# A change to a kernel

A Trainium2 kernel in Tile. Each change is traced through the code before it is run; then its result is given, and at the end why.

## The inputs

From the reference program:

~~~python
D_MODEL = 1024
BATCH = 1
SEQ = 512
DEPTH = 1
GRID_W = 64
CTX_LEN = 256
MIX_WIDTH = D_MODEL
RWKV_WIDTH = MIX_WIDTH // 2
HEAD_SIZE = 64
RWKV_HEADS = RWKV_WIDTH // HEAD_SIZE
FNET_WIDTH = MIX_WIDTH - RWKV_WIDTH
FNET_GROUPS = 8
FNET_GROUP_W = FNET_WIDTH // FNET_GROUPS
DECAY_LORA = 64
ICLR_LORA = 64
GATE_LORA = 128
N_DIR = 2
SHIFT_WIDTH = 3 * RWKV_WIDTH + N_DIR * (DECAY_LORA + ICLR_LORA + GATE_LORA)
IN_WIDTH = SHIFT_WIDTH + FNET_WIDTH
N_EXPERTS = 32
TOP_K = 4
D_FF = D_MODEL
SWIGLU_LIMIT = 7.0
SWIGLU_ALPHA = 1.702
EXPERT_BLOCK = 128
DEEPNORM_ALPHA = (2.0 * DEPTH) ** 0.25
DEEPNORM_BETA = (8.0 * DEPTH) ** -0.25
LN_EPS = 1e-5
GN_EPS = 64e-5
DEPTH_2 = 2
HEAD_DIM = 64
Q_BLOCK = 128
ROPE_THETA = 10000.0
EPS = 1e-6
NSA_HEADS = 8
NSA_KV_GROUPS = 2
NSA_CMP_LEN = 32
NSA_CMP_STRIDE = 16
NSA_CMP_HIDDEN = 128
NSA_SEL_LEN = 64
NSA_SEL_TOPK = 16
NSA_WINDOW = 512
FORCE_SCORE = 1e9
NSA_WIDTH = NSA_HEADS * HEAD_DIM
NSA_KV_WIDTH = NSA_KV_GROUPS * HEAD_DIM
def setup_inputs(seed=0):
    out = dict(first_inputs(seed))
    for name, value in second_inputs(seed + 1).items():
        if name != "x":
            out[name + "_2"] = value
    return out
def setup_inputs(seed=0):
    import zlib
    import numpy as np
    out = dict(_drawn_inputs(seed))
    spreads = {}
    factors = {'c_ctx': 2.88,
     'b_ada': 3.591,
     'w2_decay': 8.0,
     'a0': 3.39,
     'a2_iclr': 3.948,
     'r_k': 7.457,
     'k_k': 5.135,
     'k_a': 5.708,
     'gn_g': 8.0,
     'gn_b': 8.0,
     'b_fno': 8.0,
     'b_router': 8.0,
     'b1': 8.0,
     'b2': 8.0,
     'norm_g_2': 3.075,
     'mem_norm_g_2': 8.0,
     'nsa_q_norm_2': 8.0,
     'nsa_k_norm_2': 8.0,
     'cmp_pe_k_2': 8.0,
     'cmp_pe_v_2': 4.24,
     'fox_q_norm_2': 8.0,
     'fox_k_norm_2': 8.0,
     'mem_q_norm_2': 8.0,
     'mem_k_norm_2': 8.0}
    for name, (base, spread) in spreads.items():
        noise = np.random.default_rng([zlib.crc32(name.encode()), seed]).standard_normal(out[name].shape)
        drawn = base * np.exp(spread * noise) if base else spread * noise
        out[name] = __import__('jax').numpy.asarray(drawn.astype(out[name].dtype))
    for name, factor in factors.items():
        out[name] = (out[name] * factor).astype(out[name].dtype)
    return out
~~~

## The kernel

This version passes the check below. Parts that the changes do not touch are left out, as marked.

~~~python
from contextlib import ExitStack
import numpy as np
import concourse.bass as bass
import concourse.tile as tile
from concourse import mybir
from concourse.masks import make_identity
F = mybir.dt.float32
R = mybir.dt.float32r
I32 = mybir.dt.int32
AF = mybir.ActivationFunctionType
OP = mybir.AluOpType
AX = mybir.AxisListType
# ... lines 13 to 40 left out
def rowbc(ap, n, parts=128):
    return bass.AP(tensor=ap.tensor, offset=ap.offset, ap=[[0, parts], [1, n]])
def rsqrt(nc, x, y, h, t):
    nc.vector.tensor_scalar(y.bitcast(I32), x.bitcast(I32), 1, None, op0=OP.arith_shift_right)
# ... lines 45 to 56 left out
    at = [(round(x[0], 6), j, i, x[1]) if isinstance(x, tuple) else (0, j, i, x) for j, l in enumerate(lists) for i, x in enumerate(l)]
# ... lines 58 to 64 left out
def ahead(loads, parts):
    def step(j):
        def f():
            if j == 0:
                loads[0]()
            if j + 1 < len(loads):
                loads[j + 1]()
            parts[j]()
        return f
    return [step(j) for j in range(len(parts))]
class Blk1:
    def __init__(self, tc, ins, ctx, ident, ones, ps, dram):
        self.tc, self.nc, self.i, self.ps, self.dram = tc, tc.nc, ins, ps, dram
        self.ident, self.ones, self.ctx = ident, ones, ctx
        self.c = ctx.enter_context(tc.tile_pool(name="f1c", bufs=1, side="right"))
# ... lines 80 to 85 left out
        nc, I, c = self.nc, self.i, self.c
# ... lines 87 to 124 left out
    def mod_in(self, tmp):
        nc, I = self.nc, self.i
# ... lines 127 to 129 left out
        sg = tmp.tile([16, 128], F, name="csg")
        nc.scalar.activation(sg, cr, AF.Tanh, scale=0.5)
        nc.vector.tensor_scalar(sg, sg, 0.5, 0.5, op0=OP.mult, op1=OP.add)
        nc.vector.tensor_tensor(cr, cr, sg, op=OP.mult)
        p = self.psum()
        nc.tensor.transpose(p[:, :16], cr, self.ident[:16, :16])
        self.cc = self.c.tile([128, 8, 2], F, name="ccol")
        nc.vector.tensor_copy(self.cc, p[:, :16].rearrange("p (a k) -> p k a", a=2))
    def mod_first(self, wr, pool):
        nc, I, c = self.nc, self.i, self.c
# ... lines 140 to 168 left out
    def mod_rest(self, pool):
        nc, I = self.nc, self.i
        wa = I["w_ada"][0]
        self.modD = self.dram.tile([6, 1024], F, name="modR")
        acc, raw = {}, {}
        def load(q):
            def f():
                h, k = q // 8, q % 8
                w = raw[q] = pool.tile([128, 1024], F, name="mraw", tag="mraw", bufs=2)
                nc.sync.dma_start(w, wa[k * 128:(k + 1) * 128, 2048 + h * 1024:3072 + h * 1024])
            return f
# ... lines 180 to 200 left out
        def fold():
# ... lines 202 to 205 left out
            g1, b1, sh, sc, G, B = (t[:, j] for j in range(6))
# ... lines 207 to 211 left out
        return ahead([load(q) for q in range(32)], [add(q) for q in range(32)])
    def memory(self, pool):
        nc, I = self.nc, self.i
        M = {}
        self.memD = self.dram.tile([128, 8, 256], F, name="memD")
        def load():
            M["x"] = pool.tile([128, 2, 1024], F, name="memx")
            nc.sync.dma_start(M["x"], I["mem_2"][0].rearrange("(t p) n -> p t n", p=128))
            M["T"] = pool.tile([128, 8, 256], F, name="memT")
# ... lines 221 to 250 left out
    def front(self):
        tc, nc, I, c = self.tc, self.nc, self.i, self.c
        self.x0 = self.dram.tile([512, 1024], F, name="x0D")
        with tc.tile_pool(name="fh", bufs=1) as hp, tc.tile_pool(name="ft", bufs=1) as tmp, tc.tile_pool(name="fw", bufs=2) as wp:
# ... lines 255 to 258 left out
            with tc.tile_pool(name="fx", bufs=1) as xp, tc.tile_pool(name="fwa", bufs=4) as wr:
# ... lines 260 to 265 left out
                for t in range(6):
                    src = I["x"][0][t * 128:(t + 1) * 128, :] if t < 4 else I["ctx"][0][(t - 4) * 128:(t - 3) * 128, :]
# ... lines 268 to 337 left out
            def later(dst, src):
                todo.append(lambda: nc.sync.dma_start(dst, src))
            def group(c0, n, ctx, evac):
                def load(j):
                    def f():
                        cs = slice(c0 + j * 128, c0 + j * 128 + 128)
                        raw = raws[c0, j] = wp.tile([128, 8, 128], F, name="wraw")
                        nc.sync.dma_start(raw, w[:, cs].rearrange("(k p) n -> p k n", p=128))
                    return f
                def part(j):
                    def f():
                        raw = raws[c0, j]
                        hi = wp.tile([128, 8, 128], R, name="whi")
# ... lines 351 to 421 left out
            parts = ahead(sum([g[0] for g in gs], []), sum([g[1] for g in gs], []))
# ... lines 423 to 438 left out
        ss = pool.tile([128, 4, 768], F, name="kn")
# ... lines 440 to 451 left out
    def open_wkv(self):
        tc, nc, I = self.tc, self.nc, self.i
# ... lines 454 to 457 left out
        wc = self.wA = self.ctx.enter_context(tc.tile_pool(name="wA", bufs=1, side="right", reuse_waits="tile"))
# ... lines 459 to 469 left out
    def wkv(self):
        tc, nc = self.tc, self.nc
        get = self.get
        self.xa.append(self.keep(tc.tile_pool(name="xa1", bufs=1, reuse_waits="tile")))
        with tc.tile_pool(name="wB", bufs=1, reuse_waits="tile") as wc, tc.tile_pool(name="wx", bufs=2, reuse_waits="tile") as wx:
# ... lines 475 to 497 left out
        return self.wB.tile(shape, F, name=name, tag="t", bufs=self.nt[1])
# ... lines 499 to 501 left out
    def unit(self, u):
# ... lines 503 to 505 left out
        def load():
            for nm, src, on in (("k", self.kD, True), ("kn", self.knD, True), ("r", self.rD, lat)):
                if on:
                    S[nm] = self.tt(nm)
                    nc.sync.dma_start(S[nm].rearrange("p h n t -> p (h n t)"), src[:, u - (6 - src.shape[1])].rearrange("p h d t -> p (h d t)"))
        def lora(i):
            def f():
                w, src, nm = ((self.w2[0], self.lw, "sw"), (self.w2[1], self.la, "a"))[i]
# ... lines 514 to 549 left out
            nc.gpsimd.tensor_tensor(a, a, S["kn"], op=OP.mult)
# ... lines 551 to 555 left out
        def keys3():
            ar = S["ar"] = self.ubuf(u, [128, 4, 2, 4, 2, 64], "ar")
            kn = S["kn"]
# ... lines 559 to 754 left out
    def late_loads(self):
        nc, I = self.nc, self.i
# ... lines 757 to 769 left out
        def two():
# ... lines 771 to 773 left out
    def fourier(self):
        nc, X = self.nc, self.X
        def first():
# ... lines 777 to 823 left out
        nc, I, X = self.nc, self.i, self.X
# ... lines 825 to 835 left out
    def gn(self, u, room, small, done):
# ... lines 837 to 844 left out
        def load(d):
            def f():
                Z["y", d], Z["q", d], Z["v", d], Z["p", d] = room(d)
                nc.sync.dma_start(Z["y", d], self.yD[d][r0:r0 + 128, :])
                nc.sync.dma_start(Z["v", d], self.vtD[d][r0:r0 + 128, :])
                nc.sync.dma_start(Z["p", d].rearrange("p (h t) -> p h t", t=128), self.prD[:, u - 2, :, d, :])
                if d == 0:
                    Z["s"] = small.tile([128, 2, 8], F, name="gns", tag="gns", bufs=2)
            return f
# ... lines 854 to 913 left out
    def gn_end(self, pool, oh, ol, spare):
        nc, I, X = self.nc, self.i, self.X
# ... lines 916 to 926 left out
        loads, body = self.gn(5, room, pool, keep)
# ... lines 928 to 933 left out
        def fetch():
            for f in loads:
                f()
            for u in (3, 4, 2):
                for d in range(2):
                    get(d, u)
# ... lines 940 to 953 left out
    def output(self, rw, gn, W, pool, h2, hT, setup, each):
        nc, I = self.nc, self.i
        fo = self.fo
        fetch, body, turn = gn
# ... lines 958 to 986 left out
        def half(t, p, c2):
# ... lines 988 to 998 left out
        def two(t, j):
# ... lines 1000 to 1046 left out
        xh = pool.tile([128, 1024], F, name="fxh", tag="fxh", bufs=2)
        nc.scalar.activation(xh, x, AF.Identity, scale=r, bias=nb)
        h = h2[:, t]
        for k0 in (0, 4):
# ... lines 1051 to 1073 left out
def sequence():
# ... lines 1075 to 1077 left out
    two = []
    while m:
        two.append([l.pop(0), m.pop(0)] + ([l.pop(0)] if len(l) > len(m) else []))
# ... lines 1081 to 1083 left out
    for i in range(n):
        out += [three[i]] + two[i * len(two) // n:(i + 1) * len(two) // n]
# ... lines 1086 to 1094 left out
        text = "A0 B0 A1 B1 A2 B2 A3 B3 C0 D0 C1 D1 C2 D2 C3 D3 A4 B4 C4 D4 A5 B5 C5 D5"
    return [(int(c) // 4, g["ABCD".index(x)], int(c) % 4) for x, c in text.split()]
class Rows:
# ... lines 1098 to 1104 stand in the diff
        self.par = ctx.enter_context(tc.tile_pool(name="wpar", bufs=parts, side=side, reuse_waits="tile"))
    def load(self, ms, k0, raw=None):
        raw = raw or self.raw.tile([128, self.kn, 512], F, name="wraw")
        kn = raw.shape[1]
        o = 0
        for m in ms:
            n = m.shape[-1]
            self.last = self.nc.sync.dma_start(raw[:, :, o:o + n], m[k0 * 128:(k0 + kn) * 128, :].rearrange("(k p) n -> p k n", p=128))
            o += n
        return raw, o
    def split(self, raw, room=None):
        nc = self.nc
        raw, n = raw
        hi, lo = room or [self.par.tile([128, self.kn, 512], R, name="w" + a) for a in ("hi", "lo")]
        if n < 512:
            nc.scalar.activation(hi[:, :, :n], raw[:, :, :n], AF.Copy)
            nc.vector.tensor_tensor(lo[:, :, :n], raw[:, :, :n], hi[:, :, :n].bitcast(F), op=OP.subtract)
            return hi, lo
        nc.scalar.activation(hi, raw, AF.Copy)
        q = 288
        rw, hw, lw = (t.rearrange("p k n -> p (k n)") for t in (raw, hi, lo))
        m = 512 * raw.shape[1] - q
        nc.vector.tensor_tensor(lw[:, :m], rw[:, :m], hw[:, :m].bitcast(F), op=OP.subtract)
        nc.gpsimd.tensor_tensor(lw[:, m:], rw[:, m:], hw[:, m:].bitcast(F), op=OP.subtract)
# ... lines 1129 to 1140 stand in the diff
            if isplit(j):
                if n >= splits:
# ... lines 1143 to 1150 stand in the diff
def consts_moe():
    p = np.arange(128)
    tri = (p[:, None] < p[None, :]).astype(np.float32)
    e = np.arange(32)
    tie = (e[None, :] < e[:, None]).astype(np.float32)
    first = np.zeros((1, 32), np.float32)
    first[0, 0] = BIG
    iota = np.arange(512, dtype=np.float32)[None, :]
# ... lines 1159 to 1166 stand in the diff
        self.ident, self.ones = ident, ones
        E = ctx.enter_context
        self.c = E(tc.tile_pool(name="mc", bufs=1, side="right", reuse_waits="tile"))
        self.g = E(tc.tile_pool(name="mg", bufs=2, side="right", reuse_waits="tile"))
        self.t = None
# ... lines 1172 to 1174 left out
    def consts(self):
        nc, I, c = self.nc, self.i, self.c
        self.tri = c.tile([128, 128], F, name="mtri")
        nc.sync.dma_start(self.tri, I["m_tri"])
        self.tie = c.tile([32, 32], F, name="mtie")
        nc.sync.dma_start(self.tie, I["m_tie"])
        self.first = c.tile([128, 32], F, name="mfirst")
# ... lines 1182 to 1189 stand in the diff
        nc.gpsimd.tensor_copy(self.rt[:, :, :, 0], self.tokf[:, 0:1, None].to_broadcast([128, 4, 32]))
        nc.gpsimd.tensor_copy(self.rt[:, :, :, 1], self.tokf[:, 1:5, None].to_broadcast([128, 4, 32]))
        self.rt0 = c.tile([128, 4, 1, 2], BF, name="mrt0")
        nc.gpsimd.tensor_copy(self.rt0[:, :, 0, 0], self.tokf[:, 0:1].to_broadcast([128, 4]))
        nc.gpsimd.tensor_copy(self.rt0[:, :, 0, 1], self.tokf[:, 1:5])
        self.br = c.tile([128, 32], F, name="mbr")
        nc.sync.dma_start(self.br, rowbc(I["b_router"][0:1, :], 32))
        self.cap = c.tile([128, 32], F, name="mcap")
        nc.sync.dma_start(self.cap, rowbc(I["m_cap"], 32))
        self.wr = c.tile([128, 8, 32], F, name="mwr")
# ... lines 1200 to 1218 stand in the diff
        for k in range(8):
            nc.tensor.matmul(p[:, :32], hT[:, k, t * 128:(t + 1) * 128], self.wr[:, k, :], start=(k == 0), stop=(k == 7))
        lg, mx, ix = self.top
        nc.vector.tensor_tensor(lg[:, t, :], p[:, :32], self.br, op=OP.add)
        nc.vector.max(mx[:, t, :], lg[:, t, :])
        nc.vector.max_index(ix[:, t, :], mx[:, t, :], lg[:, t, :])
    def top_tiles(self, pool):
        self.top = [pool.tile([128, 4, n], dt, name="m" + a) for a, n, dt in (("lg", 32, F), ("mx", 8, F), ("ix", 8, mybir.dt.uint32))]
    def route_first(self, ixf):
# ... lines 1228 to 1230 left out
        nc.vector.tensor_scalar(e0, ixf, 0.0, None, op0=OP.is_equal)
# ... lines 1232 to 1238 left out
        nc.tensor.matmul(p[:, :T], self.tri, s0, start=True, stop=False)
# ... lines 1240 to 1245 left out
        self.idx = c.tile([128, 32 + TWO], I32, name="idxi")
# ... lines 1247 to 1260 left out
    def route(self):
        nc, c, tt = self.nc, self.c, self.t
        T, E = 4, 32
        _, mx, ix = self.top
# ... lines 1265 to 1268 left out
        nc.vector.tensor_copy(ixf, ix[:, :, 0:4].rearrange("p t k -> p k t"))
        self.route_first(ixf)
        nc.vector.tensor_tensor(oh.rearrange("p k t e -> p (k t) e"), self.iota[:, None, :E].to_broadcast([128, 16, E]),
                                ixf.rearrange("p k t -> p (k t)")[:, :, None].to_broadcast([128, 16, E]), op=OP.is_equal)
# ... lines 1273 to 1284 left out
        nc.vector.tensor_tensor(key, cnt, self.first, op=OP.add)
# ... lines 1286 to 1290 left out
        nc.vector.tensor_scalar(tmp, key[:32], own, None, op0=OP.is_equal)
        nc.vector.tensor_tensor(tmp, tmp, self.tie, op=OP.mult)
        nc.vector.tensor_scalar(tm2, key[:32], own, None, op0=OP.is_gt)
        nc.vector.tensor_tensor(tmp, tmp, tm2, op=OP.add)
        rank = tt.tile([32, 1], F, name="rank")
# ... lines 1296 to 1304 stand in the diff
        nc.vector.tensor_scalar(cc, own, float(BIG / 2), None, op0=OP.is_ge)
        nc.vector.scalar_tensor_tensor(cc, cc, -BIG, own, op0=OP.mult, op1=OP.add)
        po = self.psum()
        nc.tensor.matmul(po[0:1, 0:E], self.tokf[:32, 0:1], perm, start=True, stop=True)
        nc.tensor.matmul(po[0:1, E:2 * E], cc, perm, start=True, stop=True)
# ... lines 1310 to 1312 left out
        self.ord = c.tile([1, E], I32, name="ord")
# ... lines 1314 to 1321 left out
        nc.vector.tensor_tensor(ohr.rearrange("p k t e -> p (k t) e"), self.iota[:, None, :E].to_broadcast([128, 16, E]),
                                rk.rearrange("p k t -> p (k t)")[:, :, None].to_broadcast([128, 16, E]), op=OP.is_equal)
# ... lines 1324 to 1328 left out
        before = tt.tile([128, T, E], F, name="selb")
# ... lines 1330 to 1334 left out
        nc.tensor.matmul(pp[:, :T * E], self.tri, flat(selr), start=True, stop=False)
# ... lines 1336 to 1341 left out
        self.later = (oh, mv, ohr, pos)
# ... lines 1343 to 1355 left out
    def gates(self):
        nc, c, x_, gt = self.nc, self.c, self.x, self.gt
        ohr = self.later[2]
        T, E = 4, 32
        big = x_.tile([128, 4, T, E], F, name="gk", tag="ot", bufs=5)
        nc.gpsimd.tensor_tensor(big.rearrange("p k t e -> p (k t) e"), ohr.rearrange("p k t e -> p (k t) e"), gt.rearrange("p k t -> p (k t)")[:, :, None].to_broadcast([128, 16, E]), op=OP.mult)
        g = x_.tile([128, T, E], F, name="Gr", tag="ot", bufs=5)
# ... lines 1363 to 1365 left out
        for q in range(3):
            nc.vector.tensor_copy(self.rt[:, :, :, 2 + q], g)
            if q < 2:
                nc.vector.tensor_tensor(g, g, self.rt[:, :, :, 2 + q], op=OP.subtract)
    def gate_sums(self):
        nc, c, x_, gt = self.nc, self.c, self.x, self.gt
        oh = self.later[0]
        T, E = 4, 32
        nc.gpsimd.tensor_tensor(oh.rearrange("p k t e -> p (k t) e"), oh.rearrange("p k t e -> p (k t) e"), gt.rearrange("p k t -> p (k t)")[:, :, None].to_broadcast([128, 16, E]), op=OP.mult)
        G = x_.tile([128, T, E], F, name="Gd", tag="ot", bufs=5)
# ... lines 1376 to 1383 left out
    def pick(self, row, name, pool, tag):
        nc, c = self.nc, self.c
        ohr = self.later[2]
        big = pool.tile([128, 4, 4, 32], F, name="pk", tag=tag, bufs=12)
        for k in range(4):
            nc.gpsimd.tensor_tensor(big[:, k], ohr[:, k], row, op=OP.mult)
        sl = c.tile([128, 4, 4], F, name=name)
        nc.vector.tensor_reduce(sl.rearrange("p k t -> p (k t)"), big.rearrange("p k t e -> p (k t) e"), axis=AX.X, op=OP.add)
# ... lines 1392 to 1398 stand in the diff
            src = (self.posm if posm is None else posm)[:, t, r0:r0 + n]
            if start:
# ... lines 1401 to 1407 stand in the diff
        nc = self.nc
        p = self.psum()
        w = c1 - c0
        for r in range(n):
            for t in range(4):
                nc.tensor.matmul(p[:, r * w:(r + 1) * w], hot[t][:, r, :], (self.rt if posm is None else self.rt0)[:, t, r0 + r, c0:c1], start=(t == 0), stop=(t == 3))
# ... lines 1414 to 1416 left out
    def tokens(self, v, dst, dsti):
        self.nc.vector.scalar_tensor_tensor(dst, v[:, :, 1], 128.0, v[:, :, 0], op0=OP.mult, op1=OP.add)
        if dsti is not None:
# ... lines 1420 to 1423 left out
    def gather(self, hD, idx, n=128):
        nc, x_ = self.nc, self.x
        x = x_.tile([128, 1024], F, name="xg", tag="xg", bufs=self.gbufs)
        self.last = nc.gpsimd.indirect_dma_start(out=x[:n], out_offset=None, in_=hD, in_offset=bass.IndirectOffsetOnAxis(ap=idx, axis=0))
        return x
    def rows_tiles(self, name, n, split=True, bufs=None):
        m = 2 if n == 128 and split else 1
        return Rows([self.x.tile([128, 8, 128], R if split else F, name=name, tag=name, bufs=bufs or self.tbufs) for _ in range(m)], n, split)
    def transposed(self, src, n, x, k0):
# ... lines 1433 to 1435 left out
        for k in range(n):
            nc.tensor.transpose(p[:, k * m:(k + 1) * m], src[:m, k * 128:(k + 1) * 128], self.ident[:m, :m])
# ... lines 1438 to 1440 left out
        if x.split:
            lo = x.tiles[1][:, k0:k0 + n] if m == 128 else x.tiles[0][:, k0:k0 + n, m:]
            nc.vector.tensor_tensor(lo, v, hi.bitcast(F), op=OP.subtract)
    def mm_part(self, ps, x, w, k0, first, last, kn=None):
        nc = self.nc
        kn = kn or self.W.kn
        for k in range(kn):
            s, e = first and k == 0, last and k == kn - 1
# ... lines 1449 to 1453 left out
            two = len(x.tiles) == 2
            nc.tensor.matmul(ps, a, hi[:, k], start=s, stop=False)
            nc.tensor.matmul(ps, a, lo[:, k], start=False, stop=e and not two)
            if two:
                nc.tensor.matmul(ps, x.tiles[1][:, k0 + k], hi[:, k], start=False, stop=e)
    def swiglu(self, ps, act, c, tag=None):
        nc, x_ = self.nc, self.x
        m = act.n
        if m == 64:
            t = x_.tile([64, 512], F, name="us", tag="us", bufs=3)
            nc.scalar.activation(t, ps[64:128], AF.Copy)
            nc.vector.tensor_tensor(t, t, ps[0:64], op=OP.add)
            ps = t
        v = ps.rearrange("p (n a) -> p n a", a=2)
        gl = x_.tile([128, 256], F, name="gl", tag="gl", bufs=2)
        ln = x_.tile([128, 256], F, name="ln", tag="ln", bufs=3)
        sg = x_.tile([128, 256], F, name="sg", tag="sgm", bufs=2)
        nc.vector.tensor_scalar(gl[:m], v[:, :, 0], 7.0, None, op0=OP.min)
        nc.vector.tensor_scalar(ln[:m], v[:, :, 1], -7.0, 7.0, op0=OP.max, op1=OP.min)
        nc.scalar.activation(sg[:m], gl[:m], AF.Sigmoid, scale=1.702)
        nc.vector.scalar_tensor_tensor(ln[:m], ln[:m], 1.0, gl[:m], op0=OP.add, op1=OP.mult)
        nc.gpsimd.tensor_tensor(ln[:m], ln[:m], sg[:m], op=OP.mult)
        self.todo.append((self.now + LATE, tag, lambda: self.transposed(ln, 2, act, 2 * c)))
    def put_off(self, tag, f):
        self.late.append((self.now + LATE, tag, f))
    def tick(self):
        self.now += 1
        while self.late and self.late[0][0] <= self.now:
            self.late.pop(0)[2]()
    def flush(self, n=1):
        for _ in range(n):
# ... lines 1485 to 1489 left out
    def need(self, tag=None):
        while any(tag is None or t == tag for _, t, _ in self.late):
            self.late.pop(0)[2]()
        while any(tag is None or t == tag for _, t, _ in self.todo):
            self.todo.pop(0)[2]()
    def plan(self, before):
        nc, kn = self.nc, self.W.kn
# ... lines 1497 to 1499 left out
        def reg(r):
            if r not in regs:
                with self.tc.issue_after(self.W.last.ins):
                    regs[r] = nc.values_load(self.ord[0:1, r:r + 1], engines=[ET.SP], min_val=0, max_val=31)
            return regs[r]
        def ew(r):
            if len(self.W.loads) > len(first) + self.W.nraw:
# ... lines 1507 to 1510 left out
            e = reg(r)
            return w1[bass.ds(e, 1)].rearrange("a k n -> (a k) n"), w2[bass.ds(e, 1)].rearrange("a k n -> (a k) n")
# ... lines 1513 to 1518 stand in the diff
        self.tbufs, self.abufs, self.gbufs = 5, 6, 2
        kn = self.W.kn
# ... lines 1521 to 1526 left out
        def groups():
            done, out = {0}, []
            for r in sum(seq, []):
# ... lines 1530 to 1532 left out
                while n < 4 and r + n < 32 and CAP[r + n] == CAP[r]:
                    n += 1
                done |= set(range(r, r + n))
                out.append((r, n, 0))
                if CAP[r] > 128:
                    out.append((r, n, 128))
            return out
        def fetch(r):
            assert all(b in self.ready for b, _, _ in blocks(r)), r
            xg[r] = [self.gather(hD, idx[:m, b:b + 1], m) for b, _, m in blocks(r)]
        def unpack(r):
            xs[r] = []
            for x, (_, _, m) in zip(xg[r], blocks(r)):
                p = self.rows_tiles("x", m, not whole(r))
                for k0 in (0, 4):
                    self.todo.append((self.now, r, lambda x=x, p=p, k0=k0: self.transposed(x[:, k0 * 128:(k0 + 4) * 128], 4, p, k0)))
                xs[r].append(p)
        def up(r, cc):
            x = xs[r]
# ... lines 1552 to 1564 stand in the diff
                    begin.pop()()
            for j, p in enumerate(ps):
                self.put_off(r, lambda j=j, p=p: self.swiglu(p, acts[r][j], cc, r))
        ys = {}
        def down(r, cc):
            bl = blocks(r)
            if cc == 0:
                self.need(r)
            y = ys[r, cc] = [[x_.tile([128, 512], R, name="y", tag="y", bufs=12) for _ in range(2 if m == 128 else 1)] for _, _, m in bl]
            ps = [self.psum() for _ in bl]
            for k0 in range(0, 8, kn):
                w = self.W.next()
                for p, a in zip(ps, acts[r]):
                    self.mm_part(p, a, w, k0, k0 == 0, k0 + kn == 8)
                self.flush(1)
            def full(p, y, g):
                nc.scalar.activation(y[0], p, AF.Copy, scale=g)
                nc.vector.scalar_tensor_tensor(y[1], p, g, y[0].bitcast(F), op0=OP.mult, op1=OP.subtract)
            def half(p, y, g):
                u = x_.tile([64, 512], F, name="us", tag="us", bufs=3)
                nc.scalar.activation(u, p[64:128], AF.Copy, scale=g[64:128])
                nc.vector.scalar_tensor_tensor(u, p[0:64], g[0:64], u, op0=OP.mult, op1=OP.add)
                def parts():
                    nc.scalar.activation(y[0][0:64], u, AF.Copy)
                    nc.vector.tensor_tensor(y[0][64:128], u, y[0][0:64].bitcast(F), op=OP.subtract)
                self.put_off(None, parts)
            for p, yy, (b, _, m) in zip(ps, y, bl):
                self.put_off(None, lambda f=full if m == 128 else half, p=p, y=yy, b=b: f(p, y, gate[:, b:b + 1]))
# ... lines 1593 to 1632 left out
        self.W.ahead(self.W.nraw, 2)
        acts = {}
        every = [(g, p) for g in seq for p in order(g)]
        first, last = {}, {}
        for n, (_, (a, r, cc)) in enumerate(every):
            if a == 0:
                first.setdefault(r, n)
                last[r] = n
        ranks = sorted(first, key=lambda r: first[r])
        at = [[] for _ in every]
        tiles, rows, unp = [], [], {0: -1}
        for r in ranks:
# ... lines 1645 to 1649 left out
            if r:
                unp[r] = max([first[r] - 3, 1] + [last[q] + 1 for q in old])
                get = max([first[r] - 9, 0 if r == seq[0][1] else 2] + [unp[q] + 1 for q in oldr])
                assert get < first[r] and unp[r] <= first[r], r
                at[min(unp[r], first[r])].append(lambda r=r: unpack(r))
                at[min(get, unp[r])].insert(0, lambda r=r, q=oldr: (self.need(q[-1]) if q else None, fetch(r)))
        with self.tc.high_priority():
            fetch(0)
            unpack(0)
            self.need(0)
        fetched = self.last.ins
        self.choice()
        for t in range(4):
# ... lines 1663 to 1668 stand in the diff
        def begin():
            with self.tc.issue_after(fetched):
                self.gates()
# ... lines 1672 to 1674 left out
        begin, left = [begin], []
        for n, (g, (a, r, cc)) in enumerate(every):
            if left:
                left.pop()()
# ... lines 1679 to 1684 left out
            if a == 0:
                if cc == 0:
                    self.need(r)
                    acts[r] = [self.rows_tiles("a", m, not whole(r), self.abufs) for _, _, m in blocks(r)]
                up(r, cc)
            else:
                down(r, cc)
# ... lines 1692 to 1694 left out
            if (n in (1, 2, 3) or n % 3 == 2 and n > 3) and gs:
                left.append(prepare(*gs.pop(0)))
            if a == 1 and r == [q for b, q, h in order(g) if (b, h) == (1, cc)][-1]:
                ready = [(y, b) for r in g for y, (b, _, _) in zip(ys[r, cc], blocks(r))]
# ... lines 1699 to 1704 left out
    def count_over(self):
        nc, c, I = self.nc, self.c, self.i
        lim = c.tile([1, 32, 4], F, name="lim")
# ... lines 1708 to 1712 left out
        toti = c.tile([1, 1], I32, name="ovti")
        nc.vector.tensor_copy(toti, tot)
        self.toti = toti
    def overflow(self, hD):
        tc, nc, x_, c, I = self.tc, self.nc, self.x, self.c, self.i
        ov = self.ov
        ne = nc.values_load(self.toti[0:1, 0:1], min_val=0, max_val=128)
        def part(m, k0):
            raw, hi, lo = (x_.tile([128, 1, 512], dt, name="wo", tag="y", bufs=12) for dt in (F, R, R))
            return self.W.split(self.W.load([m], k0, raw), (hi, lo))
        with tc.If(ne > 0):
            yD = self.dram.tile([32 * 512, 1024], F, name="yO")
            z = x_.tile([128, 1024], F, name="z", tag="a", bufs=self.abufs)
# ... lines 1726 to 1728 left out
            ia = c.tile([128, 32, 4], I32, name="ia")
# ... lines 1730 to 1733 left out
            iD = self.dram.tile([128, 128], I32, name="iD")
            nc.sync.dma_start(iD.rearrange("i p -> p i"), ia.rearrange("p r j -> p (r j)"))
            tab = x_.tile([1, 128, 2], F, name="tab", tag="ot", bufs=5)
            nc.vector.tensor_copy(tab[:, :, 0], ov)
            nc.vector.tensor_copy(tab[:, :, 1].rearrange("p (r j) -> p r j", j=4), self.ordf[:, 0, :, None].to_broadcast([1, 32, 4]))
            tabi = x_.tile([1, 128, 2], I32, name="tabi", tag="ot", bufs=5)
            nc.vector.tensor_copy(tabi, tab)
            tD = self.dram.tile([128, 2], I32, name="tD")
            nc.sync.dma_start(tD, tabi.rearrange("p i a -> p (i a)").rearrange("p (i a) -> (p i) a", a=2))
            with tc.For_i(0, 128, 1) as i:
                te = x_.tile([1, 2], I32, name="te", tag="te", bufs=1)
                nc.sync.dma_start(te, tD[bass.ds(i, 1), :])
                on = nc.values_load(te[0:1, 0:1], min_val=0, max_val=1)
                with tc.If(on > 0):
                    e = nc.values_load(te[0:1, 1:2], engines=[ET.SP], min_val=0, max_val=31)
                    ix = x_.tile([128, 1], I32, name="ix", tag="ix", bufs=1)
                    nc.sync.dma_start(ix, iD[bass.ds(i, 1), :].rearrange("a p -> p a"))
                    x = self.gather(hD, ix[:, 0:1])
                    xp, ap = [self.rows_tiles("a", 128, bufs=self.abufs) for _ in range(2)]
                    for k0 in (0, 4):
                        self.transposed(x[:, k0 * 128:(k0 + 4) * 128], 4, xp, k0)
                    w1 = I["w1"][0][bass.ds(e, 1)].rearrange("a k n -> (a k) n")
                    w2 = I["w2"][0][bass.ds(e, 1)].rearrange("a k n -> (a k) n")
                    for cc in range(4):
                        br = x_.tile([1, 512], F, name="brow", tag="us", bufs=3)
                        nc.sync.dma_start(br, I["b1"][0][bass.ds(e, 1), cc * 512:(cc + 1) * 512])
                        p = self.psum()
                        nc.tensor.matmul(p, self.ones[0:1, :], br, start=True, stop=False)
                        for k0 in range(8):
                            self.mm_part(p, xp, part(w1[:, cc * 512:(cc + 1) * 512], k0), k0, False, k0 == 7, 1)
                        self.swiglu(p, ap, cc)
                        self.need()
                    y = x_.tile([128, 1024], F, name="yo", tag="a", bufs=self.abufs)
                    for cc in range(2):
                        p = self.psum()
                        for k0 in range(8):
                            self.mm_part(p, ap, part(w2[:, cc * 512:(cc + 1) * 512], k0), k0, k0 == 0, k0 == 7, 1)
                        nc.scalar.activation(y[:, cc * 512:(cc + 1) * 512], p, AF.Copy)
                    nc.sync.dma_start(yD.rearrange("(i p) d -> i p d", p=128)[bass.ds(i, 1)].rearrange("a p d -> (a p) d"), y)
            row = c.tile([128, 4, 32], F, name="rowo")
            offs = c.tile([128, 32], F, name="offs")
            nc.vector.tensor_scalar(offs, self.iota[:, :32], 512.0, None, op0=OP.mult)
            nc.vector.tensor_tensor(row, self.later[3], offs[:, None, :].to_broadcast([128, 4, 32]), op=OP.add)
            over = c.tile([128, 4, 32], F, name="over")
            nc.vector.tensor_tensor(over, self.later[3], self.cap[:, None, :].to_broadcast([128, 4, 32]), op=OP.is_ge)
            gto = self.pick(over, "gto", x_, "y")
            nc.vector.tensor_tensor(gto, gto, self.gt, op=OP.mult)
            slot = c.tile([128, 4, 4], I32, name="sloti")
            nc.vector.tensor_copy(slot, self.pick(row, "slotf", x_, "y"))
            for t in range(4):
                self.add_rows(yD, slot, gto, t)
    def biases(self):
# ... lines 1786 to 1788 left out
        def piece(t, cc):
            def f():
                p = self.psum()
                s = slice(cc * 512, (cc + 1) * 512)
# ... lines 1793 to 1795 left out
        return [piece(t, cc) for t in range(4) for cc in range(2)]
# ... lines 1797 to 1806 left out
    def run(self, acc, x1, gt2):
        self.acc = acc
        with self.tc.tile_pool(name="mx", bufs=2, reuse_waits="tile") as self.x:
# ... lines 1810 to 1817 left out
def consts2():
    T = 512
    half = 32
# ... lines 1821 to 1832 left out
    tri = (q <= k).astype(np.float32)
# ... lines 1834 to 1852 left out
class Blk2:
    def __init__(self, tc, ins, ctx, ident, ones, W, dram, xa, memD, memg):
        self.tc, self.nc, self.i, self.W, self.dram = tc, tc.nc, ins, W, dram
        self.ident, self.ones = ident, ones
        E = ctx.enter_context
        self.xa, self.memD, self.memg = xa, memD, memg
        self.b1 = E(tc.tile_pool(name="b2b1", bufs=1, reuse_waits="tile"))
        self.b2 = E(tc.tile_pool(name="b2b2", bufs=2, reuse_waits="tile"))
        self.ps = E(tc.tile_pool(name="b2ps", bufs=1, space=PSUM, reuse_waits="tile"))
        self.late = []
        self.got = {}
    def consts(self):
        nc, I, c = self.nc, self.i, self.b1
        def load(name, shape, src):
            t = c.tile(shape, F, name=name)
            nc.sync.dma_start(t, src)
            return t
        self.cmask = load("cmask", [128, 512], I["c_cmask"])
        self.tri = load("tri", [128, 128], I["c_tri"])
# ... lines 1872 to 1875 left out
        nc, I, c = self.nc, self.i, self.b1
# ... lines 1877 to 1887 left out
        I = self.i
# ... lines 1889 to 1911 left out
    def parts(self, ws):
# ... lines 1913 to 1920 left out
        for _, f in pieces:
# ... lines 1922 to 1926 left out
    def gemm(self, x, tiles, evac, kch=8, n=512):
        nc, kn = self.nc, self.W.kn
# ... lines 1929 to 1956 left out
        nc.vector.tensor_tensor(lo, v, hi.bitcast(F), op=OP.subtract)
# ... lines 1958 to 1984 left out
    def q_pair(self, src, bufs=4):
# ... lines 1986 to 2008 left out
        nc.vector.tensor_tensor(kl, p, kh.bitcast(F), op=OP.subtract)
# ... lines 2010 to 2085 left out
    def x_tile(self, t):
        return [self.b1.tile([128, 8, 128], R, name=f"x{a}{t}", tag=f"x{a}{t}") for a in "hl"]
# ... lines 2088 to 2109 left out
    def mem_prep(self, l, slots):
        nc = self.nc
        M = {}
        def load():
            M["x"] = self.S(slots[0], "memx", shape=(8, 256))
            nc.sync.dma_start(M["x"], self.memD)
            M["p"] = [self.S(slots[1 + a], "mem" + "hl"[a], R, (2, 8, 128)) for a in range(2)]
# ... lines 2117 to 2156 left out
    def start(self, acc, x2):
        nc, I, b2 = self.nc, self.i, self.b2
# ... lines 2159 to 2161 left out
        for r, src in ((g, I["ln2_g"][0]), (b, I["ln2_b"][0]), (self.grow, I["norm_g_2"][0])):
# ... lines 2163 to 2188 left out
        A, B = [rT[j] for j in (0, 1, 4, 7)], [rT[j] for j in (2, 3, 5, 6, 8, 9, 10, 11)]
# ... lines 2190 to 2192 left out
    def layer(self, l, dst):
        nc, I, b1, b2 = self.nc, self.i, self.b1, self.b2
# ... lines 2195 to 2261 left out
        def parts(key):
# ... lines 2263 to 2527 left out
        def ev_ns(t, p):
            sg = b2.tile([128, 512], F, name="sgn", tag="sq")
# ... lines 2530 to 2548 left out
        src = self.xD
# ... lines 2550 to 2578 left out
def build(tc, i, out, stop=None, dbg=None):
    nc=tc.nc
    with ExitStack() as top:
        E=top.enter_context
        pc=E(tc.tile_pool(name="top",bufs=1))
# ... lines 2584 to 2589 left out
        xa=[E(tc.tile_pool(name="xa0",bufs=1,side="right"))]
        with ExitStack() as one:
            ps=lambda n: tc.tile_pool(name=n,bufs=1,space=bass.MemoryType.PSUM,reuse_waits="tile")
# ... lines 2593 to 2598 left out
            W=Weights(tc,one,side="right")
# ... lines 2600 to 2602 left out
            with ps("ps2") as b.ps, tc.tile_pool(name="ho",bufs=1,reuse_waits="tile") as ho:
# ... lines 2604 to 2606 left out
                with tc.tile_pool(name="op",bufs=1,reuse_waits="tile") as op:
# ... lines 2608 to 2611 left out
                with tc.tile_pool(name="mt",bufs=1,reuse_waits="tile") as m.t:
# ... lines 2613 to 2620 left out
        with ExitStack() as two:
            W=Weights(tc,two,raw=3,parts=3,side="right")
# ... lines 2623 to 2643 left out
~~~

## The check

Each version is built for the chip and then run in the instruction-level simulator with its race detector on. The run must end, and the outputs must be finite and agree with the reference within bounds. A version can fail by a data race, a semaphore race, a deadlock, NaN or inf, wrong values, a read of memory that it has not written, or a refusal by the build. The simulator fills memory that was never written with NaN and refuses most reads of bytes that still belong to an earlier tile. Tile gives a tile its slot at its first write; tiles of one tag take their slots in the order in which the code first writes them, while other ready work may be reordered; a deadlock over slots is found when the kernel is built. The race detector takes semaphore waits and drains, with what follows from them, as order. Queue order serves between TensorE's matmuls and transposes, except in the row-tile case below; on another engine it does not order a compute instruction's write after an earlier compute instruction's read, whatever the distance. It also counts as data races, when nothing orders them, two engines on one PSUM bank and 32-partition quadrant, reads included; two matmuls from different row tiles of one tiling mode into one bank and quadrant; and two Pool instructions in which different Q7 cores both read or both write the same 16 partitions, the cores being counted from each operand's start partition. A wait on an engine's compute instruction covers its earlier compute instructions. Most reads of SBUF or PSUM bytes last written under another tensor's name are refused, padding included.

## Change 1, to the kernel above

~~~diff
--- before.py
+++ after.py
@@ -1098,7 +1098,7 @@
     def __init__(self, tiles, n, split):
         self.tiles, self.n, self.split = tiles, n, split
 class Weights:
-    def __init__(self, tc, ctx, raw=7, parts=4, kn=2, side="left"):
+    def __init__(self, tc, ctx, raw=8, parts=4, kn=2, side="left"):
         self.tc, self.nc, self.kn = tc, tc.nc, kn
         self.nraw, self.nsplit = raw, parts - 1
         self.raw = ctx.enter_context(tc.tile_pool(name="wraw", bufs=raw, side=side, reuse_waits="tile"))
@@ -1129,12 +1129,20 @@
         return hi, lo
     def stream(self, parts):
         self.parts, self.loads, self.splits, self.used = parts, [], [], 0
-    reach = 4
+    reach, free = 4, True
+    limit = None
     def ahead(self, loads, splits):
-        while len(self.loads) < min(self.used + loads, len(self.parts)):
-            m, k0 = self.parts[len(self.loads)][:2]
-            self.loads.append(self.load(m(), k0))
         isplit = lambda j: self.parts[j][-1] is not False
+        def fetch():
+            top = min(len(self.parts), self.limit or len(self.parts))
+            while len(self.loads) < top:
+                j = len(self.loads)
+                q = j - self.nraw
+                if j >= self.used + loads if loads else q >= 0 and q >= (len(self.splits) if isplit(q) else self.used):
+                    break
+                m, k0 = self.parts[j][:2]
+                self.loads.append(self.load(m(), k0))
+        fetch()
         n = sum(isplit(j) for j in range(self.used, len(self.splits)))
         while len(self.splits) < min(len(self.loads), self.used + self.reach):
             j = len(self.splits)
@@ -1143,8 +1151,9 @@
                     break
                 n += 1
             self.splits.append(self.split(self.loads[j]) if isplit(j) else self.loads[j][0])
+        fetch()
     def next(self, splits=None):
-        self.ahead(self.nraw, self.nsplit if splits is None else splits)
+        self.ahead(0 if self.free else self.nraw, self.nsplit if splits is None else splits)
         out = self.splits[self.used]
         self.used += 1
         return out
@@ -1159,8 +1168,7 @@
     tok = np.stack([p.astype(np.float32)] + [np.full(128, t, np.float32) for t in range(4)], 1)
     caps = np.array([CAP], np.float32)
     lim = np.array([[float(max(128 * j, CAP[r])) if 128 * (j + 1) > CAP[r] else 1e6 for r in range(32) for j in range(4)]], np.float32)
-    two = np.concatenate([iota[:, :64], iota[:, :64]], 1)
-    return {"m_cap": caps, "m_tri": tri, "m_tie": tie, "m_first": first, "m_iota": iota, "m_two": two, "m_tok": tok, "m_lim": lim}
+    return {"m_cap": caps, "m_tri": tri, "m_tie": tie, "m_first": first, "m_iota": iota, "m_tok": tok, "m_lim": lim}
 class Moe:
     def __init__(self, tc, ins, ctx, ident, ones, W, ps, dram, small):
         self.tc, self.nc, self.i, self.W, self.ps, self.dram = tc, tc.nc, ins, W, ps, dram
@@ -1182,8 +1190,6 @@
         nc.sync.dma_start(self.first, rowbc(I["m_first"], 32))
         self.iota = c.tile([128, 512], F, name="miota")
         nc.sync.dma_start(self.iota, rowbc(I["m_iota"], 512))
-        self.two = c.tile([128, 128], F, name="mtwo")
-        nc.sync.dma_start(self.two, rowbc(I["m_two"], 128))
         self.tokf = c.tile([128, 5], F, name="mtokf")
         nc.sync.dma_start(self.tokf, I["m_tok"])
         self.rt = c.tile([128, 4, 32, 5], BF, name="mrt")
@@ -1200,19 +1206,21 @@
         nc.sync.dma_start(self.wr, I["w_router"][0].rearrange("(k p) e -> p k e", p=128))
     def consts2(self, pool):
         nc, I, c = self.nc, self.i, self.c
-        self.halves = [c.tile([64, 128], R, name=f"mhalf{a}") for a in range(2)]
-        self.b1 = c.tile([64, 2048], R, name="mb1")
-        zero = pool.tile([64, 128], F, name="mz", tag="mz", bufs=1)
+        self.halves = [[c.tile([128, 128], R, name=f"mhalf{a}") for _ in range(2)] for a in range(2)]
+        self.b1 = c.tile([128, 1024], R, name="mb1")
+        zero = pool.tile([128, 128], F, name="mz", tag="mz", bufs=1)
         nc.gpsimd.memset(zero, 0.0)
-        for t in self.halves:
+        self.perm = c.tile([128, 2, 32], R, name="permr")
+        nc.gpsimd.tensor_copy(self.perm.rearrange("p c e -> p (c e)"), zero[:, :64])
+        for t in self.halves[0] + self.halves[1]:
             nc.gpsimd.tensor_copy(t, zero)
         for a in range(2):
             t = pool.tile([128, 1024], F, name="mb1r", tag="fxh", bufs=2)
             s = slice(a * 1024, (a + 1) * 1024)
-            t = t[0:32]
-            nc.sync.dma_start(t, I["b1"][0][:, s])
-            nc.scalar.activation(self.b1[0:32, s], t, AF.Copy)
-            nc.gpsimd.tensor_tensor(self.b1[32:64, s], t, self.b1[0:32, s].bitcast(F), op=OP.subtract)
+            p = slice(a * 64, a * 64 + 32)
+            nc.sync.dma_start(t[p], I["b1"][0][:, s])
+            nc.scalar.activation(self.b1[p], t[p], AF.Copy)
+            nc.gpsimd.tensor_tensor(self.b1[a * 64 + 32:a * 64 + 64], t[p], self.b1[p].bitcast(F), op=OP.subtract)
     def logits(self, t, hT):
         nc = self.nc
         p = self.psum()
@@ -1296,9 +1304,8 @@
         nc.vector.tensor_reduce(rank, tmp, axis=AX.X, op=OP.add)
         perm = tt.tile([32, E], F, name="perm")
         nc.vector.tensor_scalar(perm, self.iota[:32, :E], rank, None, op0=OP.is_equal)
-        self.perm = c.tile([64, E], R, name="permr")
-        nc.vector.tensor_copy(self.perm[0:32], perm)
-        nc.vector.tensor_copy(self.perm[32:64], perm)
+        for a in range(4):
+            nc.vector.tensor_copy(self.perm[a * 32:a * 32 + 32, a // 2], perm)
         dr = tt.tile([32, E], F, name="drank")
         nc.vector.tensor_scalar(dr, self.ident[:32, :32], rank, None, op0=OP.mult)
         cc = tt.tile([32, 1], F, name="ccol")
@@ -1392,7 +1399,8 @@
         return sl
     def hots(self, r0, n, start, two, posm=None):
         nc = self.nc
-        iob = (self.two if two else self.iota)[:, None, :128].to_broadcast([128, n, 128])
+        a = 2 if two else 1
+        iob = self.iota[:, None, None, :128 // a].to_broadcast([128, n, a, 128 // a])
         hot = []
         for t in range(4):
             h = self.g.tile([128, 4, 128], BF, name="hot", tag="hot", bufs=4)
@@ -1401,7 +1409,7 @@
                 s2 = self.g.tile([128, 8], F, name="hots", tag="hots", bufs=4)
                 nc.vector.tensor_scalar(s2[:, :n], src, -float(start), None, op0=OP.add)
                 src = s2[:, :n]
-            nc.vector.tensor_tensor(h[:, :n], iob, src[:, :, None].to_broadcast([128, n, 128]), op=OP.is_equal)
+            nc.vector.tensor_tensor(h[:, :n].rearrange("p n (a j) -> p n a j", a=a), iob, src[:, :, None, None].to_broadcast([128, n, a, 128 // a]), op=OP.is_equal)
             hot.append(h)
         return hot
     def index(self, hot, r0, n, c0, c1, posm=None):
@@ -1513,6 +1521,7 @@
         def parts(r, a, cc):
             return [(lambda: [ew(r)[a][:, cc * 512:(cc + 1) * 512]], k0, not whole(r)) for k0 in range(0, 8, kn)]
         first = [(lambda m=m: [m], k0) for m, k0 in before]
+        self.W.free, self.W.limit = False, len(first) + 7
         self.W.stream(first + sum([parts(r, a, cc) for g in sequence() for a, r, cc in order(g)], []))
     def experts(self, hD, x1, gt2):
         nc, x_, c, I = self.nc, self.x, self.c, self.i
@@ -1552,13 +1561,14 @@
             ps = [self.psum() for _ in x]
             half = self.halves[where[r]]
             if cc == 0 and not whole(r):
-                nc.gpsimd.tensor_copy(half[:, 0:64], self.perm[:, r:r + 1].bitcast(F).to_broadcast([64, 64]))
+                for a in range(2):
+                    nc.gpsimd.tensor_copy(half[a][:, 0:64], self.perm[:, a, r:r + 1].bitcast(F).to_broadcast([128, 64]))
             for k0 in range(0, 8, kn):
                 w = self.W.next()
                 for p, xx in zip(ps, x):
                     if k0 == 0:
-                        pm = half if xx.n == 64 else self.perm[:, r:r + 1].to_broadcast([64, 128])
-                        nc.tensor.matmul(p, pm, self.b1[:, cc * 512:(cc + 1) * 512], start=True, stop=False)
+                        pm = half[cc // 2] if xx.n == 64 else self.perm[:, cc // 2, r:r + 1].to_broadcast([128, 128])
+                        nc.tensor.matmul(p, pm, self.b1[:, cc % 2 * 512:(cc % 2 + 1) * 512], start=True, stop=False)
                     self.mm_part(p, xx, w, k0, False, k0 + kn == 8)
                 self.flush(1)
                 if begin and k0 == 2:
@@ -1663,6 +1673,7 @@
             for a in range(2):
                 nc.scalar.activation(self.acc[t][:, a * 512:(a + 1) * 512], self.iota, AF.Copy, scale=0.0)
         self.overflow(hD)
+        self.W.limit, self.W.free = None, True
         gs = groups()
         where = {r: min(sum(not whole(q) for q in g[:j]), 1) for g in seq for j, r in enumerate(g)}
         ots = {}
~~~

### Trace

1. The hunks, in order.
- `Weights.__init__`: default `raw` goes from 7 to 8, so pool `wraw` gains one [128, 2, 512] fp32 slot, 4096 B per partition.
- `ahead`/`next`: a new `fetch()` runs before and after the splits; `free` and `limit` gate the loads.
- `consts_moe`, `consts`: `m_two` and tile `mtwo` are removed.
- `consts2`: `halves` becomes four [128,128] tiles, `b1` becomes [128,1024], `mz` becomes [128,128], and `perm` moves here as [128,2,32], zeroed on GpSimd.
- `route`: four VectorE copies into `self.perm`.
- `hots`: `iota` with a 4-D broadcast replaces `two`.
- `plan`: `free` off, `limit = len(first) + 7`.
- `up`: two GpSimd copies into `half[a]`; the bias matmul contracts over 128 rows.
- `experts`: after `overflow`, `limit` off, `free` on.

2. Does `fetch()` take a `wraw` slot whose last reader is traced later? The break reads as `(j >= used + loads) if loads else (q >= 0 and q >= ...)`. In free mode load j is gated by part q = j − nraw. It is allowed only when q < `len(self.splits)` for a split part, whose raw tile is last read in `split`, or q < `self.used` for an unsplit part, whose raw tile feeds the matmuls. First call of a free stream, nraw 3: loads 0 to 2, break at q = 0; splits 0 and 1; the second fetch adds loads 3 and 4. Middle trip, nraw 8, used 20, all split: splits reach 23, loads reach 31. `used` rises after `ahead`, so unsplit part 20 stays protected while `next` hands it out. At the end `top` stops the loop at `len(self.parts)`. Load j follows the readers of part q in trace order.

3. Does the load run so far ahead that slots form a cycle? Load q + nraw may wait on split q, which waits on a `wpar` slot freed by matmuls of an earlier part. Those matmuls need only earlier loads. The split loop and `nsplit` are unchanged, so the chain points backward only.

4. Can `limit` starve `next`? `self.splits[self.used]` needs `used < limit`. Between `plan` and the reset, the printed consumers are those of `first`, and `self.W.ahead(self.W.nraw, 2)`. With `used = len(first)` the passing code loaded 7 ahead; now the bound 8 is cut to `len(first) + 7`, the same count. `up` and `down` run after the reset. In `ew`, the test `len(self.W.loads) > len(first) + self.W.nraw` moves by one part; its body is left out.

5. Space. Growth per partition: `wraw` +4096, `halves` 1024 to 2048, `perm` 128 to 256, `mz` unchanged at 512. Savings: `b1` 8192 to 4096, `mtwo` −512. Net +640 B while `mc` is open. `wraw` opens earlier than `mc` may, so an earlier phase could carry +4096 B; those lines and the totals are left out, so no sum can be formed.

6. Who writes `b1`? For a = 0, `p` is 0:32: hi on partitions 0–31, lo on 32–63, columns 0–1023 of the bias. For a = 1, `p` is 64:96: hi on 64–95, lo on 96–127, columns 1024–2047. All 128 partitions × 1024 columns are written. The DMA fills `t[p]` and only `t[p]` is read.

7. The GpSimd subtract at a = 1 reads `t[64:96]` and `self.b1[64:96]`, both from partition 64, and writes from 96. The Trainium skill, "VectorE: DVE Perf Modes", says the back end refuses such an instruction when its SBUF inputs start at different partitions; these agree. Core rule: the two subtracts read 0–31 and 64–95, and write 32–63 and 96–127, so no 16 partitions are shared. The new neighbour, the copy into `perm`, reads `zero` from partition 0 across 128, as do the `halves` copies, so each core meets the partitions it wrote in the memset. Within each of these two sets no two cores collide.

8. Is `perm` fully written before its first read? The copy from `zero[:, :64]` covers all 2 × 32 columns on 128 partitions, under the name `permr`, in fp32r. `route` then writes a = 0: [0:32, 0]; a = 1: [32:64, 0]; a = 2: [64:96, 1]; a = 3: [96:128, 1]. Each has one input from partition 0 and an output starting on a quadrant boundary. Tile orders the VectorE write after the GpSimd write. `route` needs `consts2` to have run first; the call order in `build` is left out. `consts2` uses tag `fxh` of the pool of `output`, and `logits`, which feeds `route`, takes the `hT` that `output` produces; the printed lines show no conflict.

9. Bias values. cc = 0: `perm[:, 0, r]` is the one-hot on 0–63 and zero on 64–127; `b1[:, 0:512]` yields hi + lo of columns 0–511. cc = 1: columns 512–1023. cc = 2: `perm[:, 1, r]` selects partitions 64–127, `b1[:, 0:512]` there holds columns 1024–1535. cc = 3: 1536–2047. The masked rows are finite values times zero. This equals the old slice `cc * 512`.

10. PSUM. The bias matmul keeps `start=True`, an output of 128 partitions × 512 columns, one bank. Its operands now start at partition 0 with 128 rows, matching the `mm_part` matmuls that follow, so no second row tile writes the bank.

11. `half`. `half[a][:, 0:64]` gets the column of rank r; columns 64–127 stay zero, so the bias lands on output partitions 0–63 only, and `swiglu` adds the halves once. `where[r]` is 0 or 1, indexing `halves` as before. Both copies occur at cc = 0, so `half[1]` must survive to cc = 3, the lifetime the single tile already needed. Both copies read `perm` from partition 0 across 128; the earlier cross-engine writers are ordered by Tile, and the rewrite for the next rank waits on the matmul readers.

12. `hots`. With `two`, a = 2: `iota[:64]` repeats twice, giving 0..63, 0..63, the old `two` row. Otherwise a = 1 and the row is 0..127. Each operand has three free dims; both inputs start at partition 0. The output view `p n (a j)` covers the same 128 columns. Other uses of `self.two` are not printed.

13. Forecast. No fault follows from the printed lines. The riskiest new access is the early reuse of a `wraw` slot, closed by `q >= (len(self.splits) if isplit(q) else self.used)`. Next comes the read of `self.perm[:, cc // 2, r:r + 1]` over 128 partitions, closed by the zero copy in `consts2`. The open risks are a refusal for space and the shifted test in `ew`, both resting on lines left out. The version should pass.

Verdict before the run: it passes the check (chance of passing: 70 in 100).

### Result

The version deadlocked.

~~~text
DeadlockException: Deadlock detected!
Tile mhalf0_5880 (needed by I-5889, InstTensorCopy from kernel.py::1216) is waiting for a slot of tag 'mhalf0' (without tag= or offset=, a tile's tag is its name) of pool 'mc' (bufs=1); all of that tag's slots are held by mhalf0_5879.
Tile mhalf1_5882 (needed by I-5891, InstTensorCopy from kernel.py::1216) is waiting for a slot of tag 'mhalf1' (without tag= or offset=, a tile's tag is its name) of pool 'mc' (bufs=1); all of that tag's slots are held by mhalf1_5881.
Tile whi_8730 (needed by I-8732, InstActivation from kernel.py::1123) is waiting for a slot of tag 'whi' (without tag= or offset=, a tile's tag is its name) of pool 'wpar' (bufs=4); all of that tag's slots are held by whi_6504, whi_6509, whi_8608, whi_8647.
If the tiles on a line above must be live at the same time, raise bufs= for their tag or give some of them another tag.
  line 2651, in kernel: with tile.TileContext(nc) as tc:
~~~

## Trying a fix

The build reports that `mhalf0_5880` waits while `mhalf0_5879` holds the only slot of tag `mhalf0` in pool `mc` (bufs=1), and that `mhalf1_5882` waits on `mhalf1_5881` in the same way. The change made `self.halves` a nested list, `[[c.tile([128, 128], R, name=f"mhalf{a}") for _ in range(2)] for a in range(2)]`. The name uses only `a`, so each pair of tiles shares one tag and one slot. The first tile of a pair is still read by `up` after the loop `for t in self.halves[0] + self.halves[1]` writes the second at its `tensor_copy`, and its later reads in `up` stand behind matmuls that read the second, so the slot is never freed. The `whi_8730` line names four held `wpar` slots; it likely follows, because the matmuls that free them stand behind this wait. A repair can give the four live tiles four slots. Distinct names do that at the very line at fault, and leave the sizes and the indexing alone.

~~~diff
--- before.py
+++ after.py
@@ -1207,5 +1207,5 @@
     def consts2(self, pool):
         nc, I, c = self.nc, self.i, self.c
-        self.halves = [[c.tile([128, 128], R, name=f"mhalf{a}") for _ in range(2)] for a in range(2)]
+        self.halves = [[c.tile([128, 128], R, name=f"mhalf{a}{b}") for b in range(2)] for a in range(2)]
         self.b1 = c.tile([128, 1024], R, name="mb1")
         zero = pool.tile([128, 128], F, name="mz", tag="mz", bufs=1)
~~~

Four names give four tags, so each of the tiles has its own slot in `mc` and no first write waits for a sibling. Pool `mc` grows by two tiles of 512 B per partition, 1024 B in all, which the smaller `b1` more than pays for within that pool. The remaining risks are the total with the eighth `wraw` slot, and a separate cause behind the `whi_8730` line, since the freer load order and `ew` rest partly on unprinted lines. Chance of passing: 85 in 100.

The patched version was refused by the build.

~~~text
ValueError: Not enough space for pool "op" with 66.25 kb per partition, max_allocated=0 in MemoryType.SB. There was 65.6875 kb per partition left
  Pool allocated at kernel.py:2618
  line 2652, in kernel: build(tc, args, out[0])
  line 2592, in build: with ExitStack() as top:
~~~

### A second try, on top of the first

The first cause is not refuted: the build now stops for space at pool `op`, before any slot scheduling, so this run cannot show that the deadlock is gone. The patch fell short because its four tags cost room. Pool `op` asks 66.25 kb of 65.6875 kb left, 0.5625 kb or 576 B too much. Against the passing kernel, `wraw` adds 4096 B per partition, the four `mhalf` tiles 1024 B and `perm` 128 B, while `b1` gives back 4096 B and `mtwo` 512 B: 640 B more, so the passing version likely had 64 B spare. The repair must save 576 B and still hold no two live tiles in one slot. Two [128, 128] tiles under the names `mhalf0` and `mhalf1` save 1024 B; `up` then fills the rank's tile from `self.perm[:, cc // 2, r:r + 1]` before each `cc`. The eighth `wraw` slot and the 128-row bias stay.

~~~diff
--- before.py
+++ after.py
@@ -1207,5 +1207,5 @@
     def consts2(self, pool):
         nc, I, c = self.nc, self.i, self.c
-        self.halves = [[c.tile([128, 128], R, name=f"mhalf{a}{b}") for b in range(2)] for a in range(2)]
+        self.halves = [c.tile([128, 128], R, name=f"mhalf{a}") for a in range(2)]
         self.b1 = c.tile([128, 1024], R, name="mb1")
         zero = pool.tile([128, 128], F, name="mz", tag="mz", bufs=1)
@@ -1213,5 +1213,5 @@
         self.perm = c.tile([128, 2, 32], R, name="permr")
         nc.gpsimd.tensor_copy(self.perm.rearrange("p c e -> p (c e)"), zero[:, :64])
-        for t in self.halves[0] + self.halves[1]:
+        for t in self.halves:
             nc.gpsimd.tensor_copy(t, zero)
         for a in range(2):
@@ -1561,12 +1561,11 @@
             ps = [self.psum() for _ in x]
             half = self.halves[where[r]]
-            if cc == 0 and not whole(r):
-                for a in range(2):
-                    nc.gpsimd.tensor_copy(half[a][:, 0:64], self.perm[:, a, r:r + 1].bitcast(F).to_broadcast([128, 64]))
+            if not whole(r):
+                nc.gpsimd.tensor_copy(half[:, 0:64], self.perm[:, cc // 2, r:r + 1].bitcast(F).to_broadcast([128, 64]))
             for k0 in range(0, 8, kn):
                 w = self.W.next()
                 for p, xx in zip(ps, x):
                     if k0 == 0:
-                        pm = half[cc // 2] if xx.n == 64 else self.perm[:, cc // 2, r:r + 1].to_broadcast([128, 128])
+                        pm = half if xx.n == 64 else self.perm[:, cc // 2, r:r + 1].to_broadcast([128, 128])
                         nc.tensor.matmul(p, pm, self.b1[:, cc % 2 * 512:(cc % 2 + 1) * 512], start=True, stop=False)
                     self.mm_part(p, xx, w, k0, False, k0 + kn == 8)
~~~

The saving of 1024 B exceeds the missing 576 B, and with `mc` and `wraw` both open the total is 384 B below the passing kernel, so later pools should fit too. Each tag has one tile and one slot. Each refill of `half` follows the earlier bias matmuls in program order, so Tile orders it and no cycle arises. The open risk is that the `whi_8730` wait had its own cause in the new load order, which no run has yet excluded. Chance of passing: 83 in 100.

The patched version passed the check.

The run confirms that `mhalf0` and `mhalf1` with one tile each build, fit and keep the values; it was not run on a chip. The `whi_8730` wait is gone too, so it had no cause that outlived the patch. This cures the fault, but gives up preparing both copies at cc = 0: a split rank now takes four copies into `half` instead of two, each refill after the previous cc's bias matmul. Distinct names were never shown to pass alone.

## Why change 1 failed

The deciding rule is in the message: without `tag=`, a tile's tag is its name, and pool `mc` is opened with `bufs=1`. A second tile of a name waits for the release of the first, which needs all its accesses, those in `up` included. The kernel before the change made one tile per name.

The second rule is space: each tag of an open pool keeps its own room, unless its tiles are placed with `offset=`. Separate tags for the four tiles cured the sharing but took 1024 B more per partition, which pool `op` then lacked. Two tiles refilled for each cc need neither a shared slot nor that room.

On a chip. The build stops while the instructions are being ordered, so no program exists and nothing reaches a chip.

The trace in hindsight. Step 1 recorded "`halves` becomes four [128,128] tiles" without their names or tags, and no later step counted slots in `mc`. Step 5 booked "`halves` 1024 to 2048", which assumes four slots; with two tags of 512 B each the failing version held 1024 B, and its net was 4096 + 128 − 4096 − 512 = −384 B. The +640 B of step 5 fits the first try instead, and the open space risk of step 13 came true there.

Step 11 came closest: "`half[1]` must survive to cc = 3, the lifetime the single tile already needed". It saw that both tiles live together, yet never asked whether `half[0]` and `half[1]` could both hold a slot. The printed `name=f"mhalf{a}"` with `for _ in range(2)`, set against `tc.tile_pool(name="mc", bufs=1, ...)`, answers that. Step 3 searched for slot cycles in `wraw` and `wpar` only. Its sentence "Those matmuls need only earlier loads" is false in this version: for a split rank the bias matmul that opens each 64-row accumulation in `up` also needs `half[cc // 2]`, and the second tile of each name never gets its slot. Step 13's "No fault follows from the printed lines" is therefore false.

To carry over. When a change makes more tiles without `tag=`, check which of them share a name, for instance because the name leaves out a loop index. Count the tiles per name that must be live together against the `bufs` of their tag, and add up the room that extra tags or a larger `bufs` take before giving each tile its own slot.
